# A change to a kernel

A Trainium2 kernel in raw Bass. Each change is traced through the code before it is run; then its result is given, and at the end why.

## The inputs

From the reference program:

~~~python
D_MODEL = 1024
BATCH = 1
SEQ = 256
DEPTH = 2
N_MIXERS = 2
N_SSD_LAYERS = (DEPTH + N_MIXERS - 1) // N_MIXERS
N_MLA_LAYERS = DEPTH // N_MIXERS
N_SUBLAYERS = 3
D_FF = 2816
FFN_RES_WEIGHT = 0.5
NORM_EPS = 1e-6
SSD_EXPAND = 2
D_INNER = SSD_EXPAND * D_MODEL
SSD_HEAD_DIM = 64
SSD_HEADS = D_INNER // SSD_HEAD_DIM
SSD_GROUPS = 8
SSD_HEADS_PER_GROUP = SSD_HEADS // SSD_GROUPS
SSD_STATE = 128
SSD_CONV = 5
SSD_CHUNK = 128
SSD_CONV_CH = D_INNER + 2 * SSD_GROUPS * SSD_STATE
SSD_IN = D_INNER + SSD_CONV_CH + 2 * SSD_HEADS
SSD_NORM_GROUP = D_INNER // SSD_GROUPS
MLA_HEADS = 16
MLA_Q_LORA = 384
MLA_KV_LORA = 256
MLA_NOPE = 64
MLA_ROPE = 32
MLA_V = 64
MLA_QK = MLA_NOPE + MLA_ROPE
MLA_IN = MLA_Q_LORA + MLA_KV_LORA + MLA_ROPE
ROPE_THETA = 10000.0
ATTN_Q_BLOCK = 128
MAX_POS_OFFSET = 1024
MIX_WIDTH = D_MODEL
RWKV_WIDTH = MIX_WIDTH // 2
HEAD_SIZE = 64
RWKV_HEADS = RWKV_WIDTH // HEAD_SIZE
DECAY_LORA = 64
AAA_LORA = 64
MV_LORA = 32
GATE_LORA = 128
def setup_inputs(seed=0):
    out = dict(first_inputs(seed))
    for name, value in second_inputs(seed + 1).items():
        if name != "x":
            out[name + "_2"] = value
    return out
def setup_inputs(seed=0):
    import zlib
    import numpy as np
    out = dict(_drawn_inputs(seed))
    spreads = {}
    factors = {'ssd_conv_b': 4.225,
     'ssd_d': 7.223,
     'mla_q_norm_g': 8.0,
     'mla_kv_norm_g': 4.238,
     'mla_q_head_g': 8.0,
     'mla_k_head_g': 8.0,
     'ada_b_2': 5.023,
     'ln1_g_2': 8.0,
     'w_up_2': 64.0,
     'a0_2': 6.565,
     'a_up_2': 7.354,
     'vres_down_2': 8.0,
     'vres_mu_2': 8.0,
     'vres_v0_2': 34.729,
     'vres_up_2': 8.0,
     'k_k_2': 64.0,
     'k_a_2': 8.0,
     'r_k_2': 7.165,
     'lnx_g_2': 64.0,
     'lnx_b_2': 64.0,
     'pool_scale_2': 64.0,
     'ln2_g_2': 64.0,
     'lnf_g_2': 31.035,
     'w0_2': 8.0,
     'peer_q_2': 4.028,
     'peer_keys_2': 4.54,
     'peer_u_2': 4.454,
     'peer_v_2': 3.638}
    for name, (base, spread) in spreads.items():
        noise = np.random.default_rng([zlib.crc32(name.encode()), seed]).standard_normal(out[name].shape)
        drawn = base * np.exp(spread * noise) if base else spread * noise
        out[name] = jnp.asarray(drawn.astype(out[name].dtype))
    for name, factor in factors.items():
        out[name] = (out[name] * factor).astype(out[name].dtype)
    return out
~~~

## The kernel

This version passes the check below. Parts that the changes do not touch are left out, as marked.

~~~python
from contextlib import ExitStack
import numpy as np
import concourse.bass as bass
from concourse import mybir
F32 = mybir.dt.float32
BF16 = mybir.dt.bfloat16
I32 = mybir.dt.int32
U32 = mybir.dt.uint32
ALU = mybir.AluOpType
ACT = mybir.ActivationFunctionType
AX = mybir.AxisListType
P = 128
D = 1024
T = 256
DT = D // P
TT = T // P
FF = 2816
FT = FF // P
# ... lines 19 to 22 left out
MH, NOPE, ROPE, QK, MV = 16, 64, 32, 96, 64
# ... lines 24 to 26 left out
CH = 16
NCH = T // CH
GN_EPS = 64e-5
# ... lines 30 to 35 stand in the diff
    def add(name, count):
# ... lines 37 to 59 stand in the diff
BASE, NBLOCKS = stream_plan()
COLS = {}
def _cols():
    n = 0
    for name, k in [
        ("c", 8), ("c_2", 8), ("norm_g", 48), ("b_mod", 144), ("ada_b", 96), ("ln1", 16), ("ln2", 16), ("lnf", 8),
# ... lines 66 to 73 left out
NCOLS = _cols()
CONSTS = {}
def _consts():
    n = 0
    for name, k in [("ident", P), ("ones", P), ("iota", P), ("half", P), ("mask4", 4 * P), ("maskn", 2 * P),
                    ("restart", T), ("recip", 4 * T), ("rope", QK), ("causal", 2 * P)]:
        CONSTS[name] = (n, k)
        n += k
    return n
# ... lines 83 to 89 stand in the diff
    "ssd_exp", "ssd_m", "ssd_y", "ssd_yev", "ssd_yz", "ssd_ysq", "ssd_ysum", "ssd_ysqrt", "ssd_yn",
    "mla_w", "mla_latsq", "mla_latsum", "mla_latsqrt", "mla_lat", "mla_proj", "mla_pev", "mla_kpe", "mla_sq",
    "mla_sum", "mla_sqrt", "mla_qkn", "mla_rot", "mla_rope", "mla_angr", "mla_ang", "mla_logit", "mla_max", "mla_exp",
    "mla_prob", "mla_pt", "mla_pts", "mla_o", "mla_oev",
    "rw_w", "rw_shift", "rw_lo", "rw_lora", "rw_gates", "rw_vres", "rw_vresa", "rw_kksq", "rw_kksum", "rw_kksqrt",
    "rw_ld", "rw_exps", "rw_feat", "rw_zeroed", "rw_tr", "rw_trev", "rw_mat", "rw_matev", "rw_neu", "rw_neuev",
    "rw_x", "rw_xev", "rw_pq", "rw_pqev", "rw_gh", "rw_ghev", "rw_zy", "rw_zyev", "rw_step", "rw_state",
    "rw_y", "rw_yall", "rw_mean", "rw_cent", "rw_zpad", "rw_var", "rw_sd", "rw_bonus", "rw_bon", "rw_mix", "rw_pool", "rw_pl",
# ... lines 98 to 109 stand in the diff
        h = sb("h", [P, DT, T])
        vfirst = sb("vfirst", [P, 4, T])
        cols = sb("cols", [P, NCOLS])
        kept = sb("kept", [P, KEPT])
        ident, ones, iota, half = (kept[:, i * P:(i + 1) * P] for i in range(4))
# ... lines 115 to 121 stand in the diff
        PS = ctx.enter_context(nc.psum_tensor("psum", [P, 8, 512], F32))
        acc = PS[:, 4:8, :].rearrange("p b (s t) -> p (b s) t", s=2)
        sil = work[:, 0:1024].rearrange("p (b t) -> p b t", b=4)
        gat = work[:, 1024:2048].rearrange("p (b t) -> p b t", b=4)
        SQ = AR[:, 120:128, :]
        ATF = AR[:, 0:FT, :]
        def col(name, k=0, n=1):
            return cols[:, COLS[name] + k:COLS[name] + k + n]
        def const(name):
            s, n = CONSTS[name]
            return consts_d[:, s:s + n]
# ... lines 133 to 138 left out
        EV, n_ev = {}, 0
        for name, count in (("ssd_z", ZT), ("ssd_xbc", XBCT), ("ssd_dt", 1), ("mla_in", 6), (("mix_in", 0), 18),
                            (("peer_q", 0), 16), (("mix_in", 1), 19), (("peer_q", 1), 16)):
# ... lines 142 to 147 stand in the diff
        DTF, AF, SF, AUX = (AR[0:64, 80 + i, :] for i in range(4))
        NST = AR[:, 84, 0:128].rearrange("p (a b) -> p a b", a=TT)
        DTT = AR[:, 84, 128:256].rearrange("p (a b) -> p a b", a=TT)
# ... lines 151 to 158 left out
        IDB = ctx.enter_context(nc.sbuf_tensor("ident_bf16", [P, P], BF16))
# ... lines 160 to 171 left out
        STAT = AR[:, 30, :]
# ... lines 173 to 219 left out
        block = ctx.enter_context(nc.Block())
        @block.sync
        def _(sp):
            sp.dma_start(cols[:, :], cols_d).then_inc(sem["loads"], 16)
            sp.dma_start(x[:, :, :], x_d).then_inc(sem["loads"], 16)
            sp.dma_start(kept[:, :], consts_d[:, 0:KEPT]).then_inc(sem["loads"], 16)
            for s in range(RING):
                sp.dma_start(ring[:, s, :], stream[s]).then_inc(slot_full[s], 16)
            full = (NBLOCKS - RING) // RING
            with sp.Fori(0, full) as i:
                for s in range(RING):
                    sp.wait_ge(sem["block_used"], i * RING + (s + 1))
                    sp.dma_start(ring[:, s, :], stream[i * RING + (s + RING)]).then_inc(slot_full[s], 16)
            for n in range((full + 1) * RING, NBLOCKS):
                sp.wait_ge(sem["block_used"], n - RING + 1)
                sp.dma_start(ring[:, n % RING, :], stream[n]).then_inc(slot_full[n % RING], 16)
            sp.wait_ge(sem["out_ready"], DT)
            sp.dma_start(out_d, h[:, :, :]).then_inc(sem["out_done"], 16)
            sp.wait_ge(sem["out_done"], 16)
        @block.tensor
        def _(pe):
# ... lines 241 to 260 stand in the diff
                    mm = pe.matmul(PS[:, 2, 0:T], ones, SQ[:, d, :], start=(d == 0), stop=(d == DT - 1))
                mm.then_inc(sem["norm_sum"], 1)
            def h_in(s):
# ... lines 264 to 267 left out
            def add_rows(w, rhs):
                for d in range(DT):
                    mm = pe.matmul(acc[:, d, :], w[:, d, :], rhs, start=False, stop=False, skip_group_check=True)
                return mm
            def ffn(s, f):
                h_in(s)
                base = BASE["ffn", f]
                def pair(n, k, i):
                    for half_ in range(2):
                        w = arrived(base + n + half_, i)
                        if half_ == 0:
                            pe.wait_ge(sem["ffn_a"], i * 4 + (FT * f + k - 1 + PRIME - 2))
                        for d in range(DT):
                            mm = pe.matmul(PS[:, k % 2, half_ * T:(half_ + 1) * T], w[:, d, :], h[:, d, :],
                                           start=(d == 0), stop=(d == DT - 1))
                        mm.then_inc(sem["block_used"], 1)
                with pe.Fori(0, FT // 4) as i:
                    for k in range(4):
                        pair(2 * k, k, i)
                for k in range(FT // 4 * 4, FT):
                    pair(2 * k, k, 0)
                open_acc()
                rows = base + 2 * FT
                with pe.Fori(0, FT // 8) as i:
                    for k in range(8):
                        w = arrived(rows + k, i)
                        pe.wait_ge(sem["ffn_a"], i * 8 + (FT * f + k + 1 + PRIME - 2))
                        add_rows(w, ATF[:, i * 8 + k, :]).then_inc(sem["block_used"], 1)
                for k in range(FT // 8 * 8, FT):
                    w = arrived(rows + k)
                    pe.wait_ge(sem["ffn_a"], FT * f + k + 1 + PRIME - 2)
                    add_rows(w, ATF[:, k, :]).then_inc(sem["block_used"], 1)
            def project(first, count, ev, width=P, rows=0):
                if ev + PRIME > 0:
                    pe.wait_ge(sem["proj_evac"], ev + PRIME)
                def one(k, i):
                    w = arrived(first + k, i)
                    pe.wait_ge(sem["proj_evac"], i * 8 + (ev + k - 1 + PRIME))
                    for d in range(DT):
                        mm = pe.matmul(PS[rows:rows + width, k % 2, 0:T], w[:, d, 0:width],
                                       h[:, d, :], start=(d == 0), stop=(d == DT - 1))
                    mm.then_inc(sem["block_used"], 1)
                if count // 8:
                    with pe.Fori(0, count // 8) as i:
# ... lines 312 to 315 left out
            def out_project(first, rhs, ktiles=8):
                for d in range(DT):
                    for b in range(ktiles // 8):
                        w = arrived(first + d * (ktiles // 8) + b)
                        for k in range(8):
                            mm = pe.matmul(acc[:, d, :], w[:, k, :], rhs(8 * b + k), start=(b == 0 and k == 0),
                                           stop=(b == ktiles // 8 - 1 and k == 7))
                        mm.then_inc(sem["block_used"], 1)
            def ssd():
                h_in(1)
                b0 = BASE["ssd_in"]
# ... lines 327 to 383 left out
                for g in range(SSD_GROUPS):
                    pe.wait_ge(sem["ssd_ysq"], 1)
                    for j in range(2):
                        mm = pe.matmul(acc[:, g, :], ones, AR[:, 16 + 2 * g + j, :], start=(j == 0), stop=(j == 1))
                mm.then_inc(sem["ssd_ysum"], 1)
                pe.wait_ge(sem["ssd_yn"], ZT)
                out_project(BASE["ssd_out"], lambda k: Y[:, k, :], 16)
            def mla():
                h_in(4)
                b0 = BASE["mla_in"]
                project(b0, 5, EV["mla_in"])
                w = arrived(b0 + 5)
                pe.wait_ge(sem["proj_evac"], EV["mla_in"] + 5 + PRIME)
                for d in range(DT):
                    mm = pe.matmul(PS[64:96, 1, 0:T], w[:, d, 0:ROPE], h[:, d, :], start=(d == 0), stop=(d == DT - 1))
                mm.then_inc(sem["block_used"], 1)
                pe.wait_ge(sem["mla_latsq"], 1)
                for k in range(3):
                    pe.matmul(PS[:, 1, 0:T], ones, SQM[:, k, :], start=(k == 0), stop=(k == 2))
                for k in range(2):
                    mm = pe.matmul(PS[:, 1, T:2 * T], ones, SQM[:, 3 + k, :], start=(k == 0), stop=(k == 1))
# ... lines 405 to 428 left out
                for n in range(16):
# ... lines 430 to 432 left out
                    pe.matmul(PS[0:QK, n % 2, :], ones[0:QK, 0:QK], flat(SQM[0:QK, 2 * (n % 8):2 * (n % 8) + 2, :]),
# ... lines 434 to 477 left out
                out_project(BASE["mla_out"], lambda k: OT[:, k, :])
            def rwkv(l):
                h_in(6 + 2 * l)
                project(BASE["mix_in", l], 18, EV["mix_in", l])
                if l == 1:
                    w = arrived(BASE["mix_in", 1] + 18)
                    pe.wait_ge(sem["proj_evac"], EV["mix_in", 1] + 18 + PRIME)
                    for d in range(DT):
                        mm = pe.matmul(PS[0:32, 0, 0:T], w[:, d, 0:32], h[:, d, :], start=(d == 0), stop=(d == DT - 1))
                    mm.then_inc(sem["block_used"], 1)
# ... lines 488 to 493 left out
                for m in range(4):
                    pe.matmul(acc[:, m, :], WUP[64:128, m * P:(m + 1) * P], LO[64:128, :], start=True, stop=True)
                for m in range(4):
                    mm = pe.matmul(acc[:, 4 + m, :], GUP[:, m * P:(m + 1) * P], GD, start=True, stop=True)
# ... lines 498 to 635 left out
                out_project(BASE["mix_out", l], lambda k: YR[:, k, :] if k < 4 else PL[:, k - 4, :])
            def peer(l):
                h_in(7 + 2 * l)
                project(BASE["peer_q", l], 16, EV["peer_q", l])
# ... lines 640 to 658 left out
                with pe.Fori(0, T // 8) as i:
# ... lines 660 to 668 left out
                base = BASE["uv", l]
                def down(n, j, i):
                    w = arrived(base + n, i)
                    pe.wait_ge(sem["pe_gelu"], i * 4 + (NK * l + j - 1 + PRIME))
                    for d in range(DT):
                        mm = pe.matmul(PS[:, j % 2, 0:T], w[:, d, :], h[:, d, :], start=(d == 0), stop=(d == DT - 1))
                    mm.then_inc(sem["block_used"], 1)
                def up(n, j, i):
                    w = arrived(base + n, i)
                    pe.wait_ge(sem["pe_gated"], i * 4 + (NK * l + j + 1 + PRIME))
                    add_rows(w, gat[:, j % 4, :]).then_inc(sem["block_used"], 1)
                down(0, 0, 0)
                whole = (NK - 1) // 4
                with pe.Fori(0, whole) as i:
                    for k in range(4):
                        down(1 + 2 * k, k + 1, i)
                        up(2 + 2 * k, k, i)
                for j in range(4 * whole, NK - 1):
# ... lines 687 to 704 stand in the diff
        def _(act):
            chain = [0]
            def link(ins):
                chain[0] += 1
                ins.then_inc(sem["act_chain"], 1)
                act.wait_ge(sem["act_chain"], chain[0])
            def ready(n, i=0):
                act.wait_ge(sem["block_used"], i * RING + (n + 1))
            def norm_squares(s):
                for d in range(DT):
                    if s:
                        act.wait_ge(sem["x_upd"], 8 * (s - 1) + d + 1)
                    act.activation(SQ[:, d, :], x[:, d, :], ACT.Square).then_inc(sem["norm_sq"], 1)
                act.wait_ge(sem["norm_var"], s + 1)
                act.activation(rs[:, :], rv[:, :], ACT.Sqrt).then_inc(sem["norm_sqrt"], 1)
# ... lines 720 to 726 stand in the diff
                def gate(k, i):
                    act.wait_ge(sem["block_used"], i * 8 + (base + 2 * k + 2))
                    act.activation(sil[:, k % 4, :], PS[:, k % 2, 0:T], ACT.Silu).then_inc(sem["ffn_silu"], 1)
                with act.Fori(0, FT // 4) as i:
                    for k in range(4):
                        gate(k, i)
                for k in range(FT // 4 * 4, FT):
                    gate(k, 0)
            def ssd():
                b0 = BASE["ssd_in"]
                with act.Fori(0, ZT // 8) as i:
                    for k in range(8):
                        ready(b0 + k, i)
                        act.activation(Z[:, i * 8 + k, :], PS[:, k % 2, 0:T], ACT.Silu)\
                           .then_inc(sem["proj_evac"], 1)
                with act.Fori(0, XBCT // 8) as i:
                    for k in range(8):
                        ready(b0 + ZT + k, i)
# ... lines 745 to 747 left out
                        act.activation(AR[:, i * 8 + (16 + k), :], CVA[:, k % 4, :], ACT.Silu,
                                       bias=cols[:, bass.ds(i * 8 + (COLS["conv_b"] + k), 1)], scale=1.0)\
                           .then_inc(sem["conv_silu"], 1)
                ready(b0 + ZT + XBCT)
                act.activation(AUX, PS[0:64, 0, 0:T], ACT.Abs, bias=col("dt_bias")[0:64, :], scale=1.0)
                act.activation(DTF, PS[0:64, 0, 0:T], ACT.Relu, bias=col("dt_bias")[0:64, :], scale=1.0)\
                   .then_inc(sem["proj_evac"], 1)
                act.wait_ge(sem["proj_evac"], EV["ssd_dt"] + 1 + PRIME)
                link(act.activation(eps[0:64, 2:3], col("a_log")[0:64, :], ACT.Exp))
                act.activation(AUX, AUX, ACT.Exp, scale=-1.0).then_inc(sem["ssd_abs"], 1)
# ... lines 758 to 764 left out
                act.activation(flat(NST), PS[:, 0, 0:P], ACT.Copy, scale=-1.0)
# ... lines 766 to 770 left out
                for n in range(2 * SSD_HEADS):
# ... lines 772 to 776 left out
                    act.activation(EXB[:, n % 2, 0:T], PS[:, n % 2, 0:T], ACT.Exp, bias=NST[:, u, main:main + 1], scale=1.0)
                    act.activation(EXB[:, n % 2, T:T + P], PS[:, n % 2, T:T + P], ACT.Exp, bias=NST[:, u, other:other + 1],
                                   scale=1.0).then_inc(sem["ssd_exp"], 1)
# ... lines 780 to 783 left out
            def mla():
                b0 = BASE["mla_in"]
                for k in range(5):
                    ready(b0 + k)
                    act.activation(AR[:, 24 + k, :], PS[:, k % 2, 0:T], ACT.Copy)\
                       .then_inc(sem["proj_evac"], 1)
                ready(b0 + 5)
# ... lines 791 to 824 left out
                for n in range(MH + 1):
                    if n < MH:
# ... lines 827 to 829 left out
                        for q in range(TT):
                            e = act.activation(PROB[:, n % 2, q, :], PS[:, n % 2, q * T:(q + 1) * T], ACT.Exp,
                                               bias=STAT[:, 8 * n + 2 + q:8 * n + 3 + q], scale=QK ** -0.5,
# ... lines 833 to 840 left out
            def rwkv(l):
                first, shifted = BASE["mix_in", l], 14 * l
                act.wait_ge(sem["rw_zpad"], l + 1)
                for n in range(18 + l):
                    ready(first + n)
# ... lines 846 to 859 left out
                for m in range(4):
                    e = act.activation(LD[:, m, :], PS[:, m // 2, (m % 2) * T:(m % 2 + 1) * T], ACT.Sigmoid,
                                       bias=col("w0", 4 * l + m), scale=1.0)
                e.then_inc(sem["rw_gates"], 1)
                for m in range(4):
                    e = act.activation(AA[:, m, :], acc[:, m, :], ACT.Sigmoid, bias=col("a0", 4 * l + m), scale=1.0)
                e.then_inc(sem["rw_gates"], 1)
                act.activation(flat(GG), flat(acc[:, 4:8, :]), ACT.Copy).then_inc(sem["rw_gates"], 1)
                if l == 1:
                    act.wait_ge(sem["rw_vres"], 1)
                    for m in range(4):
                        e = act.activation(S0[:, m, :], PS[:, m // 2, (m % 2) * T:(m % 2 + 1) * T], ACT.Sigmoid,
                                           bias=col("vres_v0", m), scale=1.0)
# ... lines 873 to 877 left out
                act.activation(flat(EM), flat(LL), ACT.Exp, scale=-1.0)
# ... lines 879 to 881 left out
            def peer(l):
                for n in range(16):
                    ready(BASE["peer_q", l] + n)
# ... lines 885 to 895 left out
                with act.Fori(0, T // 8) as i:
                    for k in range(2):
                        act.wait_ge(sem["pe_w"], i * 2 + (64 * l + k + 1 + 2))
                        act.activation(WALL[:, bass.ds(i * 8 + 4 * k, 4), :].rearrange("p a b -> p (a b)"), PS[:, k, :], ACT.Copy)\
                           .then_inc(sem["pe_wev"], 1)
                base = BASE["uv", l]
                def gelu(j, i):
                    act.wait_ge(sem["block_used"], i * 8 + (base + max(1, 2 * j)))
# ... lines 904 to 906 left out
                with act.Fori(0, NK // 4 - 1) as i:
# ... lines 908 to 916 left out
            act.wait_ge(sem["inits"], 4)
            act.wait_ge(sem["loads"], 48)
            act.activation(cond[:, :], cols[:, 0:16], ACT.Silu).then_inc(sem["cond_ready"], 1)
            for s in range(NSUB):
# ... lines 921 to 932 left out
            norm_squares(NSUB)
        @block.vector
        def _(dve):
            chain = [0]
            def link(ins):
                chain[0] += 1
                ins.then_inc(sem["dve_chain"], 1)
                dve.wait_ge(sem["dve_chain"], chain[0])
            def ready(n):
                dve.wait_ge(sem["block_used"], n + 1)
            def inverse_root(r, v, t):
                link(dve.reciprocal(r, r))
# ... lines 945 to 974 stand in the diff
                def product(k, i):
                    dve.wait_ge(sem["ffn_silu"], i * 4 + (FT * f + k + 1))
# ... lines 977 to 988 stand in the diff
                    for k in range(8):
                        o = CVA[:, k % 4, :]
                        dve.wait_ge(sem["proj_evac"], i * 8 + (EV["ssd_xbc"] + k + 1 + PRIME))
                        dve.wait_ge(sem["conv_silu"], i * 8 + (k - 3 + PRIME))
                        for j in range(CONV):
                            w = cols[:, bass.ds(i * 40 + (cw + 5 * k + j), 1)]
                            src = PADS[:, k % 4, j:j + T]
                            if j == 0:
                                ins = dve.tensor_scalar(o, src, w, None, ALU.mult)
                            else:
                                dve.wait_ge(sem["conv_step"], i * 40 + (5 * k + j))
                                ins = dve.scalar_tensor_tensor(o, src, w, o, ALU.mult, ALU.add)
                            ins.then_inc(sem["conv_step"], 1)
# ... lines 1002 to 1019 left out
                def out_pair(p):
                    dve.wait_ge(sem["ssd_y"], 2 * p + 2)
                    dve.scalar_tensor_tensor(Y[:, p, :], XS[:, p, :], col("ssd_d", p), PS[:, 4 + p % 2, 0:T], ALU.mult, ALU.add)\
# ... lines 1023 to 1043 left out
                dve.tensor_scalar(flat(CM), flat(acc), 1.0 / 256, EPS, ALU.mult, ALU.add).then_inc(sem["ssd_var"], 1)
                dve.wait_ge(sem["ssd_ysqrt"], 1)
                inverse_root(flat(BM), flat(CM), flat(AR[:, 16:24, :]))
# ... lines 1047 to 1053 stand in the diff
                c3 = 2 * np.pi - c1 - c2
                pi = float(np.float32(np.pi))
                magic = 12582912.0
                link(dve.tensor_copy(ANG[:, 1, :], ANG[:, 0, :].bitcast(I32)))
                link(dve.tensor_scalar(ANG[:, 1, :], ANG[:, 1, :], col("freq")[0:QK, :], None, ALU.mult))
                link(dve.tensor_scalar(ANG[:, 2, :], ANG[:, 1, :], 1.0 / (2 * np.pi), magic, ALU.mult, ALU.add))
# ... lines 1060 to 1063 left out
                link(dve.tensor_scalar(ANG[:, 2, :], ANG[:, 1, :], np.pi / 2, None, ALU.add))
                link(dve.tensor_scalar(ANG[:, 3, :], ANG[:, 2, :], pi, -2 * np.pi, ALU.is_gt, ALU.mult))
# ... lines 1066 to 1072 left out
                for k in range(5):
                    e = dve.scalar_tensor_tensor(AR[:, 24 + k, :], AR[:, 24 + k, :], col("q_norm", k) if k < 3 else col("kv_norm", k - 3),
# ... lines 1075 to 1081 left out
                for n in range(16):
# ... lines 1083 to 1089 left out
                    dve.scalar_tensor_tensor(two, two, col("q_head" if n < 8 else "k_head")[0:QK, :], r, ALU.mult, ALU.mult)\
# ... lines 1091 to 1101 left out
                for n in range(MH + 3):
# ... lines 1103 to 1114 left out
                            e = dve.tensor_scalar(p, p, STAT[:, c + 6 + q:c + 7 + q], None, ALU.mult)
                        e.then_inc(sem["mla_prob"], 1)
                    if n >= 3 and n % 2 == 1 and (n - 3) // 2 < 8 and n - 3 < MH:
# ... lines 1118 to 1124 stand in the diff
                for n in list(range(14)) + [18] * l:
                    rows = 32 if n == 18 else P
                    z = ZPAD[0:rows, n % 4, :]
# ... lines 1128 to 1130 left out
                    mu = col("vres_mu")[0:32, :] if n == 18 else col("mu", 14 * l + n)
# ... lines 1132 to 1146 left out
                link(dve.tensor_scalar(flat(LD), flat(LD), -float(np.exp(-0.5)), None, ALU.mult))
# ... lines 1148 to 1225 left out
                for n in range(4, 8):
# ... lines 1227 to 1229 left out
                    dve.tensor_scalar(to[:, :, 0:64], src, col("even"), None, ALU.mult)
                    dve.tensor_scalar(to[:, :, 64:128], src, col("odd"), None, ALU.mult).then_inc(sem["rw_trev"], 1)
# ... lines 1232 to 1265 left out
                link(dve.tensor_tensor(YR, YR, bc(V4("lnx_g"), T), ALU.mult))
                link(dve.tensor_tensor(YR, YR, bc(V4("lnx_b"), T), ALU.add))
                link(dve.tensor_tensor(flat(YR), flat(YR), flat(S1), ALU.add))
# ... lines 1269 to 1275 stand in the diff
                link(e)
                for v, s, o, ix in groups:
                    dve.max_index(ix[:, 0:8], o[:, 0:8], v)
# ... lines 1279 to 1286 left out
            def peer(l):
# ... lines 1288 to 1324 left out
                with dve.Fori(0, T // 8) as i:
                    for k in range(2):
                        dve.wait_ge(sem["pe_w"], i * 2 + (64 * l + k - 1 + 2))
                        for j in range(4):
                            t = bass.ds(i * 8 + (4 * k + j), 1)
                            dve.tensor_scalar(OHI[:, k, j, :], iota, ijg[:, 0, t], ijg[:, 2, t], ALU.is_equal, ALU.mult)
                            e = dve.tensor_scalar(OHJ[:, k, j, :], iota, ijg[:, 1, t], None, ALU.is_equal)
                        e.then_inc(sem["pe_oh"], 1)
                with dve.Fori(0, NK // 4) as i:
# ... lines 1334 to 1345 stand in the diff
                    ssd()
                elif s == 4:
                    mla()
# ... lines 1349 to 1352 left out
            normed(NSUB)
        @block.gpsimd
        def _(pool):
            chain = [0]
            def link(ins):
# ... lines 1358 to 1363 stand in the diff
            pool.wait_ge(sem["aux_loads"], 16)
# ... lines 1365 to 1377 stand in the diff
                pool.dma_start(WUP, lora_d[l]).then_inc(sem["rw_w"], 16)
                pool.dma_start(GUP, gup_d[l]).then_inc(sem["rw_w"], 16)
                pool.dma_start(POOLW, pool_d[l]).then_inc(sem["rw_w"], 16)
                if l == 1:
                    pool.dma_start(VUP[0:32, :], vup_d).then_inc(sem["rw_w"], 16)
# ... lines 1383 to 1398 left out
                pool.wait_ge(sem["x_upd"], 8 * (7 + 2 * l))
                pool.dma_start(KEYS, keys_d[l]).then_inc(sem["pe_keys"], 16)
def _columns(v, n):
    return np.ascontiguousarray(v.reshape(n, P).T)
def _square(v):
    out = np.zeros((P, 1), np.float32)
    out[:v.size, 0] = v.reshape(-1)
    return out
def _blocks(w):
    k, n = w.shape
    m = -(-n // P)
    if m * P != n:
        w = np.concatenate([w, np.zeros((k, m * P - n), w.dtype)], axis=1)
    return w.reshape(k // 1024, 8, P, m, P).transpose(3, 0, 2, 1, 4).reshape(-1, P, 1024)
def _constants():
    c = np.zeros((P, NCONST), np.float32)
    i = np.arange(P)
    def put(name, v):
        s, n = CONSTS[name]
        c[:v.shape[0], s:s + n] = v
    put("ident", np.eye(P, dtype=np.float32))
    put("ones", np.ones((P, P), np.float32))
    put("iota", np.broadcast_to(i.astype(np.float32), (P, P)))
    put("half", (i[:, None] // HS == i[None, :] // HS).astype(np.float32))
    same = i[:, None] // CH == i[None, :] // CH
    strict = (same & (i[:, None] < i[None, :])).astype(np.float32)
    incl = (same & (i[:, None] <= i[None, :])).astype(np.float32)
    put("mask4", np.concatenate([strict, incl, strict, incl], axis=1))
    put("maskn", np.concatenate([strict.T, strict.T], axis=1))
    put("restart", np.broadcast_to((np.arange(T) % CH != 0).astype(np.float32), (P, T)))
    rope = np.zeros((QK, QK), np.float32)
    for j in range(ROPE // 2):
        rope[NOPE + ROPE // 2 + j, NOPE + j] = -1.0
        rope[NOPE + j, NOPE + ROPE // 2 + j] = 1.0
    put("rope", rope)
    put("causal", np.concatenate([np.where(i[:, None] <= i[None, :], 0, NEG), np.where(i[:, None] >= i[None, :], 0, NEG)],
                                 axis=1).astype(np.float32))
    pos = np.arange(1, T + 1, dtype=np.float32)
    put("recip", np.broadcast_to(np.concatenate([1.0 / np.minimum(pos, w) for w in (2, 4, 8, 16)]).astype(np.float32), (P, 4 * T)))
    return c
def kernel(**inputs):
    import concourse.bacc as bacc
# ... lines 1441 to 1463 stand in the diff
        put(("peer_q", l), _blocks(a["peer_q_2"][l]))
        b = BASE["uv", l]
        u = a["peer_u_2"][l].reshape(NK, NK, 8, P).transpose(1, 3, 2, 0).reshape(NK, P, 1024)
        v = a["peer_v_2"][l].reshape(NK, NK, D).transpose(1, 0, 2)
        stream[b] = u[0]
        stream[b + 1:b + 2 * NK - 1:2] = u[1:]
        stream[b + 2:b + 2 * NK - 1:2] = v[:-1]
        stream[b + 2 * NK - 1] = v[-1]
    freq = np.zeros(QK, np.float32)
    inv = (10000.0 ** (-np.arange(0, ROPE, 2, dtype=np.float32) / ROPE)).astype(np.float32)
    freq[NOPE:] = np.concatenate([inv, inv])
    parity = ((np.arange(P) // CH) % 2).astype(np.float32)
    parts = {
        "c": _columns(a["c"], 8), "c_2": _columns(a["c_2"], 8), "norm_g": _columns(a["norm_g"], 48),
        "b_mod": _columns(a["b_mod"], 144), "ada_b": _columns(a["ada_b_2"], 96), "ln1": _columns(a["ln1_g_2"], 16),
        "ln2": _columns(a["ln2_g_2"], 16), "lnf": _columns(a["lnf_g_2"], 8), "dt_bias": _square(a["ssd_dt_bias"]),
        "a_log": _square(a["ssd_a_log"]),
        "conv_w": a["ssd_conv_w"][0].reshape(CONV, XBCT, P).transpose(2, 1, 0).reshape(P, XBCT * CONV),
        "conv_b": _columns(a["ssd_conv_b"], XBCT), "ssd_d": _columns(np.repeat(a["ssd_d"][0], 64), ZT),
# ... lines 1483 to 1487 left out
        "vres_mu": _square(a["vres_mu_2"]), "vres_v0": _columns(a["vres_v0_2"], 4), "freq": _square(freq),
        "even": 1.0 - parity[:, None], "odd": parity[:, None],
    }
# ... lines 1491 to 1497 stand in the diff
        "w_ukv": ukv,
        "keys": a["peer_keys_2"].reshape(2, 16, NK, P).transpose(0, 3, 1, 2),
        "pool_w": a["pool_w_2"].transpose(0, 2, 1, 3).reshape(2, P, 512),
        "lora_up": np.concatenate([a["w_up_2"], a["a_up_2"]], axis=1),
        "gate_up": a["g_up_2"], "vres_up": a["vres_up_2"][0],
    }
    arrays = {k: np.ascontiguousarray(v) for k, v in arrays.items()}
    nc = bacc.Bacc("TRN2", target_bir_lowering=False, num_devices=1)
    aps = [nc.dram_tensor(k, v.shape, mybir.dt.from_np(v.dtype), kind="ExternalInput").ap() for k, v in arrays.items()]
    out = nc.dram_tensor("out", (P, DT, T), F32, kind="ExternalOutput").ap()
    build(nc, *aps, out)
    r = run(nc, [arrays], core_ids=[0])
    return np.ascontiguousarray(r.results[0]["out"].transpose(2, 1, 0).reshape(1, T, D))
~~~

## The check

Each version is built for the chip and then run in the instruction-level simulator with its race detector on. The run must end, and the outputs must be finite and agree with the reference within bounds. A version can fail by a data race, a semaphore race, a deadlock, NaN or inf, wrong values, a read of memory that it has not written, or a refusal by the build. The simulator fills memory that was never written with NaN and refuses most reads of bytes that still belong to an earlier tile.

## Change 1, to the kernel above

~~~diff
--- before.py
+++ after.py
@@ -30,6 +30,8 @@
 PH, NK, TOPK = 8, 128, 16
 NSUB = 10
 RING = 8
+MOD_GROUPS = {0: (1, 2), 2: (3, 4, 5), 3: (6, 7), 5: (8, 9)}
+MOD_RING = 4
 NEG = -1e30
 def stream_plan():
     base, n = {}, 0
@@ -37,23 +39,19 @@
         nonlocal n
         base[name] = n
         n += count
+    add("mod0", 24)
     for i in range(2):
-        add(("mod", 3 * i), 24)
         add(("ffn", 2 * i), 3 * FT)
-        add(("mod", 3 * i + 1), 24)
         if i == 0:
             add("ssd_in", ZT + XBCT + 1)
             add("ssd_out", 2 * DT)
         else:
             add("mla_in", 6)
             add("mla_out", DT)
-        add(("mod", 3 * i + 2), 24)
         add(("ffn", 2 * i + 1), 3 * FT)
     for l in range(2):
-        add(("mod", 6 + 2 * l), 24)
         add(("mix_in", l), 18 + l)
         add(("mix_out", l), DT)
-        add(("mod", 7 + 2 * l), 24)
         add(("peer_q", l), 2 * PH)
         add(("uv", l), 2 * NK)
     return base, n
@@ -83,7 +81,7 @@
 NCONST = _consts()
 KEPT = 4 * P
 SIGNALS = (
-    "block_used", "loads", "aux_loads", "inits", "cond_ready", "mod_cols",
+    "block_used", "loads", "aux_loads", "inits", "cond_ready", "mod_acc", "mod_sum", "mod_cols",
     "norm_sq", "norm_sum", "norm_var", "ssd_var", "mla_latvar", "mla_var", "rw_kkvar", "rw_gnvar", "norm_sqrt", "norm_scaled", "h_ready", "x_upd",
     "ffn_silu", "ffn_a", "proj_evac", "act_chain", "dve_chain", "pool_chain", "out_done", "out_ready",
     "conv_step", "conv_silu", "ssd_pads", "ssd_abs", "ssd_w", "ssd_ln", "ssd_dt", "ssd_tr", "ssd_xtok", "ssd_cb", "ssd_cb_sb", "ssd_seg",
@@ -98,12 +96,13 @@
     "pe_keys", "pe_q", "pe_sc", "pe_scev", "pe_top", "pe_exp", "pe_sm", "pe_tr", "pe_ijg",
     "pe_oh", "pe_w", "pe_wev", "pe_gelu", "pe_gated", "pe_acc",
 )
-def build(nc, stream, cols_d, consts_d, x_d, pos_d, wuq_d, wukv_d, keys_d, pool_d, lora_d, gup_d, vup_d, out_d):
+def build(nc, stream, mods, cols_d, consts_d, x_d, pos_d, wuq_d, wukv_d, keys_d, pool_d, lora_d, gup_d, vup_d, out_d):
     with ExitStack() as ctx:
         def sb(name, shape, dt=F32):
             return ctx.enter_context(nc.sbuf_tensor(name, shape, dt))
         sem = {n: ctx.enter_context(nc.semaphore(n)) for n in SIGNALS}
         slot_full = [ctx.enter_context(nc.semaphore(f"slot_full_{i}")) for i in range(RING)]
+        mod_full = [ctx.enter_context(nc.semaphore(f"mod_full_{i}")) for i in range(MOD_RING)]
         ring = sb("ring", [P, RING, 1024])
         AR = sb("arena", [P, 128, 256])
         x = sb("x", [P, DT, T])
@@ -115,7 +114,7 @@
         zeros = sb("zeros", [P, 512], BF16)
         eps = sb("eps", [P, 4])
         cond = sb("cond", [P, 16])
-        modc = sb("modc", [P, 24])
+        modc = sb("modc", [P, NSUB, 24])
         rs, rv, rt = (sb(n_, [P, T]) for n_ in ("rs", "rv", "rt"))
         work = sb("work", [P, 2048])
         ijg = sb("ijg", [P, 3, T])
@@ -142,6 +141,8 @@
             EV[name] = n_ev
             n_ev += count
         PRIME = 4
+        MODSUM = AR[:, 66:102, :].rearrange("p a b -> p (a b)").rearrange("p (n k) -> p n k", n=9)
+        MODRING = [AR[:, a:a + 4, :].rearrange("p a b -> p (a b)") for a in (22, 26, 106, 110)]
         Z, XS, BM, CM = AR[:, 0:16, :], AR[:, 16:32, :], AR[:, 32:40, :], AR[:, 40:48, :]
         XTOK = AR[:, 48:64, :].rearrange("p (a b) t -> p a (b t)", a=TT)
         Y = AR[:, 64:80, :]
@@ -241,20 +242,17 @@
             def arrived(n, i=0):
                 pe.wait_ge(slot_full[n % RING], (i + (n // RING + 1)) * 16)
                 return ring[:, n % RING, :].rearrange("p (k c) -> p k c", k=8)
-            def mod_columns(s):
+            def mod_columns(s, j):
                 if s == 0:
-                    pe.wait_ge(sem["cond_ready"], 1)
+                    pe.wait_ge(sem["block_used"], 24)
                 else:
+                    pe.wait_ge(sem["mod_acc"], 24 * s)
+                if s:
                     pe.wait_ge(sem["mod_cols"], s)
-                base = BASE["mod", s]
-                c0 = 0 if s < 6 else 8
-                with pe.Fori(0, 3) as i:
-                    for k in range(8):
-                        w = arrived(base + k, i)
-                        for d in range(DT):
-                            mm = pe.matmul(PS[:, 3, bass.ds(i * 8 + k, 1)], w[:, d, :], cond[:, c0 + d:c0 + d + 1],
-                                           start=(d == 0), stop=(d == DT - 1))
-                        mm.then_inc(sem["block_used"], 1)
+                for m in range(24):
+                    mm = pe.matmul(PS[:, 3, j * 24 + m:j * 24 + m + 1], MODSUM[:, 3 * j + m // 8, m % 8 * P:(m % 8 + 1) * P],
+                                   ones[:, 0:1], start=True, stop=True)
+                mm.then_inc(sem["mod_sum"], 1)
             def norm_sum(s):
                 for d in range(DT):
                     pe.wait_ge(sem["norm_sq"], 8 * s + d + 1)
@@ -687,18 +685,25 @@
                     down(1 + 2 * j, j + 1, 0)
                     up(2 + 2 * j, j, 0)
                 up(2 * NK - 1, NK - 1, 0)
+            def begin(s):
+                group = (0,) if s == 0 else MOD_GROUPS.get(s - 1, ())
+                if group:
+                    mod_columns(group[0], 0)
+                norm_sum(s)
+                for j in range(1, len(group)):
+                    mod_columns(group[j], j)
+                if len(group) > 1:
+                    pe.wait_ge(sem["mod_cols"], group[-1] + 1)
             pe.wait_ge(sem["inits"], 4)
             pe.wait_ge(sem["loads"], 48)
             for i in range(2):
                 for s, stage in ((3 * i, lambda: ffn(3 * i, 2 * i)), (3 * i + 1, ssd if i == 0 else mla),
                                  (3 * i + 2, lambda: ffn(3 * i + 2, 2 * i + 1))):
-                    mod_columns(s)
-                    norm_sum(s)
+                    begin(s)
                     stage()
             for l in range(2):
                 for s, stage in ((6 + 2 * l, rwkv), (7 + 2 * l, peer)):
-                    mod_columns(s)
-                    norm_sum(s)
+                    begin(s)
                     stage(l)
             norm_sum(NSUB)
         @block.scalar
@@ -720,7 +725,7 @@
             def shift(s):
                 for d in range(DT):
                     act.wait_ge(sem["norm_scaled"], 8 * s + d + 1)
-                    act.activation(h[:, d, :], h[:, d, :], ACT.Identity, bias=modc[:, d:d + 1], scale=1.0)\
+                    act.activation(h[:, d, :], h[:, d, :], ACT.Identity, bias=modc[:, s, d:d + 1], scale=1.0)\
                        .then_inc(sem["h_ready"], 1)
             def ffn(f):
                 base = BASE["ffn", f]
@@ -945,30 +950,51 @@
                 link(dve.scalar_tensor_tensor(t, r, -0.5, v, ALU.mult, ALU.mult))
                 link(dve.tensor_tensor(t, t, r, ALU.mult))
                 link(dve.scalar_tensor_tensor(r, t, 1.5, r, ALU.add, ALU.mult))
-            def mod_columns(s):
-                if s:
-                    dve.wait_ge(sem["x_upd"], 8 * s)
-                ready(BASE["mod", s] + 23)
+            def first_products():
+                dve.wait_ge(sem["cond_ready"], 1)
+                for n in range(24):
+                    t, d = divmod(n, 8)
+                    dve.wait_ge(slot_full[n % RING], (n // RING + 1) * 16)
+                    w, out = ring[:, n % RING, :], MODSUM[:, t, :]
+                    if d == 0:
+                        ins = dve.tensor_scalar(out, w, cond[:, 0:1], None, ALU.mult)
+                    else:
+                        dve.wait_ge(sem["block_used"], n)
+                        ins = dve.scalar_tensor_tensor(out, w, cond[:, d:d + 1], out, ALU.mult, ALU.add)
+                    ins.then_inc(sem["block_used"], 1)
+            def mod_products(f, d, t):
+                first = 24 * (MOD_GROUPS[f][0] - 1)
+                c, slot, out = cond[:, (0 if f < 3 else 8) + d:][:, 0:1], MODRING[d % MOD_RING], MODSUM[:, t, :]
+                dve.wait_ge(mod_full[d % MOD_RING], t * 32 + (first // MOD_RING + d // MOD_RING + 1) * 16)
+                if d == 0:
+                    ins = dve.tensor_scalar(out, slot, c, None, ALU.mult)
+                else:
+                    dve.wait_ge(sem["mod_acc"], t * 8 + (first + d))
+                    ins = dve.scalar_tensor_tensor(out, slot, c, out, ALU.mult, ALU.add)
+                ins.then_inc(sem["mod_acc"], 1)
+            def mod_columns(s, j):
+                dve.wait_ge(sem["mod_sum"], s + 1)
                 bias = col("b_mod", 24 * s, 24) if s < 6 else col("ada_b", 24 * (s - 6), 24)
                 g = col("norm_g", 8 * s, 8) if s < 6 else col("ln1" if s % 2 == 0 else "ln2", 8 * ((s - 6) // 2), 8)
-                dve.tensor_tensor(modc[:, :], PS[:, 3, 0:24], bias, ALU.add).then_inc(sem["mod_cols"], 1)
+                m = modc[:, s, :]
+                dve.tensor_tensor(m, PS[:, 3, 24 * j:24 * j + 24], bias, ALU.add).then_inc(sem["mod_cols"], 1)
                 dve.wait_ge(sem["mod_cols"], s + 1)
-                link(dve.scalar_tensor_tensor(modc[:, 8:16], modc[:, 8:16], 1.0, g, ALU.add, ALU.mult))
+                link(dve.scalar_tensor_tensor(m[:, 8:16], m[:, 8:16], 1.0, g, ALU.add, ALU.mult))
                 if s in (0, 2, 3, 5):
-                    link(dve.tensor_scalar(modc[:, 16:24], modc[:, 16:24], 0.5, None, ALU.mult))
+                    link(dve.tensor_scalar(m[:, 16:24], m[:, 16:24], 0.5, None, ALU.mult))
             def normed(s):
                 dve.wait_ge(sem["norm_sum"], s + 1)
                 dve.tensor_scalar(rv[:, :], PS[:, 2, 0:T], 1.0 / D, EPS, ALU.mult, ALU.add).then_inc(sem["norm_var"], 1)
                 dve.wait_ge(sem["norm_sqrt"], s + 1)
                 inverse_root(rs[:, :], rv[:, :], rt[:, :])
                 for d in range(DT):
-                    g = modc[:, 8 + d:9 + d] if s < NSUB else col("lnf", d)
+                    g = modc[:, s, 8 + d:9 + d] if s < NSUB else col("lnf", d)
                     dve.scalar_tensor_tensor(h[:, d, :], x[:, d, :], g, rs[:, :], ALU.mult, ALU.mult)\
                        .then_inc(sem["norm_scaled" if s < NSUB else "out_ready"], 1)
-            def residual(last):
+            def residual(s, last):
                 for d in range(DT):
                     ready(last(d | 1))
-                    dve.scalar_tensor_tensor(x[:, d, :], acc[:, d, :], modc[:, 16 + d:17 + d], x[:, d, :], ALU.mult, ALU.add)\
+                    dve.scalar_tensor_tensor(x[:, d, :], acc[:, d, :], modc[:, s, 16 + d:17 + d], x[:, d, :], ALU.mult, ALU.add)\
                        .then_inc(sem["x_upd"], 1)
             def ffn(f):
                 base = BASE["ffn", f]
@@ -977,12 +1003,18 @@
                     dve.wait_ge(sem["block_used"], i * 8 + (base + 2 * k + 2))
                     dve.tensor_tensor(ATF[:, i * 4 + k, :], sil[:, k % 4, :], PS[:, k % 2, T:2 * T], ALU.mult)\
                        .then_inc(sem["ffn_a"], 1)
+                s = (0, 2, 3, 5)[f]
                 with dve.Fori(0, FT // 4) as i:
                     for k in range(4):
                         product(k, i)
+                        mod_products(s, 2 * k, i)
+                        mod_products(s, 2 * k + 1, i)
                 for k in range(FT // 4 * 4, FT):
                     product(k, 0)
-                residual(lambda d: base + 3 * FT - 1)
+                with dve.Fori(FT // 4, 3 * len(MOD_GROUPS[s])) as t:
+                    for d in range(8):
+                        mod_products(s, d, t)
+                residual(s, lambda d: base + 3 * FT - 1)
             def ssd():
                 cw = COLS["conv_w"]
                 with dve.Fori(0, XBCT // 8) as i:
@@ -1047,7 +1079,7 @@
                 for k in range(ZT):
                     dve.scalar_tensor_tensor(Y[:, k, :], Y[:, k, :], col("ssd_g", k), BM[:, k // 2, :], ALU.mult, ALU.mult)\
                        .then_inc(sem["ssd_yn"], 1)
-                residual(lambda d: BASE["ssd_out"] + 2 * d + 1)
+                residual(1, lambda d: BASE["ssd_out"] + 2 * d + 1)
             def mla():
                 dve.wait_ge(sem["mla_w"], 64)
                 c1, c2 = 6.28125, 1.93500518798828125e-3
@@ -1118,7 +1150,7 @@
                         p = (n - 3) // 2
                         dve.wait_ge(sem["mla_o"], 2 * p + 2)
                         dve.tensor_copy(OT[:, p, :], PS[:, 4 + p % 2, 0:T]).then_inc(sem["mla_oev"], 1)
-                residual(lambda d: BASE["mla_out"] + d)
+                residual(4, lambda d: BASE["mla_out"] + d)
             def rwkv(l):
                 shifted = 14 * l
                 V4 = lambda name: col(name, 4 * l, 4)
@@ -1269,7 +1301,7 @@
                 dve.wait_ge(sem["rw_pl"], l + 1)
                 dve.tensor_tensor(PL, PS[:, 6:8, :].rearrange("p a (b t) -> p (a b) t", b=2), bc(V4("pool_scale"), T), ALU.mult)
                 dve.tensor_tensor(flat(YR), flat(YR), flat(GG), ALU.mult).then_inc(sem["rw_mix"], 1)
-                residual(lambda d: BASE["mix_out", l] + d)
+                residual(6 + 2 * l, lambda d: BASE["mix_out", l] + d)
             def top16(groups):
                 for v, s, o, ix in groups:
                     e = dve.max(o[:, 0:8], v)
@@ -1334,12 +1366,17 @@
                     for k in range(4):
                         dve.wait_ge(sem["pe_gelu"], i * 4 + (NK * l + k + 1 + PRIME))
                         dve.tensor_tensor(gat[:, k, :], sil[:, k, :], WALL[:, :, i * 4 + k], ALU.mult).then_inc(sem["pe_gated"], 1)
-                residual(lambda d: BASE["uv", l] + 2 * NK - 1)
+                residual(7 + 2 * l, lambda d: BASE["uv", l] + 2 * NK - 1)
             dve.wait_ge(sem["inits"], 4)
             dve.wait_ge(sem["loads"], 48)
+            first_products()
             for s in range(NSUB):
-                mod_columns(s)
+                group = (0,) if s == 0 else MOD_GROUPS.get(s - 1, ())
+                if group:
+                    mod_columns(group[0], 0)
                 normed(s)
+                for j in range(1, len(group)):
+                    mod_columns(group[j], j)
                 if s in (0, 2, 3, 5):
                     ffn((0, 2, 3, 5).index(s))
                 elif s == 1:
@@ -1358,6 +1395,18 @@
                 chain[0] += 1
                 ins.then_inc(sem["pool_chain"], 1)
                 pool.wait_ge(sem["pool_chain"], chain[0])
+            def mod_loads(f):
+                if f == 0:
+                    pool.wait_ge(sem["inits"], 4)
+                else:
+                    pool.wait_ge(sem["x_upd"], 8 * f)
+                first, blocks = 24 * (MOD_GROUPS[f][0] - 1), 24 * len(MOD_GROUPS[f])
+                for slot in range(MOD_RING):
+                    pool.dma_start(MODRING[slot], mods[first + slot]).then_inc(mod_full[slot], 16)
+                with pool.Fori(0, blocks // MOD_RING - 1) as i:
+                    for slot in range(MOD_RING):
+                        pool.wait_ge(sem["mod_acc"], i * MOD_RING + (first + slot + 1))
+                        pool.dma_start(MODRING[slot], mods[i * MOD_RING + (first + slot + MOD_RING)]).then_inc(mod_full[slot], 16)
             pool.memset(zeros[:, :], 0.0).then_inc(sem["inits"], 1)
             pool.memset(AR[:, 101:106, :].rearrange("p a b -> p (a b)"), 0.0).then_inc(sem["inits"], 1)
             pool.dma_start(CMASK, const("causal")).then_inc(sem["aux_loads"], 16)
@@ -1365,13 +1414,17 @@
             pool.tensor_copy(CMB, CMASK).then_inc(sem["inits"], 1)
             pool.wait_ge(sem["loads"], 48)
             pool.tensor_copy(IDB[:, :], ident).then_inc(sem["inits"], 1)
+            mod_loads(0)
             pool.wait_ge(sem["x_upd"], 16)
             pool.dma_start(WUQ, wuq_d).then_inc(sem["mla_w"], 16)
             pool.dma_start(WUKV, wukv_d).then_inc(sem["mla_w"], 16)
             pool.dma_start(RPM, const("rope")[0:QK, :]).then_inc(sem["mla_w"], 16)
             pool.dma_start(ANG[:, 0, :].bitcast(I32), pos_d[0:1, :].to_broadcast([QK, T])).then_inc(sem["mla_w"], 16)
+            mod_loads(2)
+            mod_loads(3)
             pool.wait_ge(sem["proj_evac"], EV["mla_in"] + 6 + PRIME)
             pool.tensor_copy(KH[64:96, :, :], rep(KPE[64:96, :], MH)).then_inc(sem["mla_kpe"], 1)
+            mod_loads(5)
             for l in range(2):
                 pool.wait_ge(sem["x_upd"], 8 * (6 + 2 * l))
                 pool.dma_start(RC, consts_d[:, CONSTS["mask4"][0]:CONSTS["mask4"][0] + RCN]).then_inc(sem["rw_w"], 16)
@@ -1441,23 +1494,22 @@
     from concourse.bass_utils import run_bass_kernel_spmd as run
     a = {k: np.asarray(v) for k, v in inputs.items()}
     stream = np.empty((NBLOCKS, P, 1024), np.float32)
+    mods = np.concatenate([a[n][i].reshape(DT, P, -1, D).transpose(2, 0, 1, 3).reshape(-1, P, D)
+                           for n in ("w_mod", "ada_w_2") for i in range(2)])
     def put(name, blocks):
         stream[BASE[name]:BASE[name] + len(blocks)] = blocks
     for i in range(2):
-        for s in range(3):
-            put(("mod", 3 * i + s), _blocks(a["w_mod"][i][:, s * 3072:(s + 1) * 3072]))
         for s in range(2):
             b = BASE["ffn", 2 * i + s]
             stream[b:b + 2 * FT:2] = _blocks(a["ffn_w_gate"][i, s])
             stream[b + 1:b + 2 * FT:2] = _blocks(a["ffn_w_up"][i, s])
             stream[b + 2 * FT:b + 3 * FT] = a["ffn_w_down"][i, s].reshape(FT, P, 1024)
+    put("mod0", mods[:24])
     put("ssd_in", _blocks(a["ssd_w_in"][0]))
     put("ssd_out", _blocks(a["ssd_w_out"][0]))
     put("mla_in", _blocks(a["mla_w_in"][0]))
     put("mla_out", _blocks(a["mla_w_out"][0]))
     for l in range(2):
-        for s in range(2):
-            put(("mod", 6 + 2 * l + s), _blocks(a["ada_w_2"][l][:, s * 3072:(s + 1) * 3072]))
         w = a["w_in_2"][l]
         put(("mix_in", l), _blocks(w if l == 0 else np.concatenate([w, a["vres_down_2"][0]], axis=1)))
         put(("mix_out", l), _blocks(a["w_out_2"][l]))
@@ -1491,7 +1543,7 @@
     cols = np.concatenate([parts[n] for n in COLS], axis=1).astype(np.float32)
     ukv = a["mla_w_ukv"][0].reshape(2, P, MH, 2, 64).transpose(1, 0, 3, 2, 4).reshape(P, 2, 2048)
     arrays = {
-        "stream": stream, "columns": cols, "constants": _constants(),
+        "stream": stream, "mod_weights": mods[24:], "columns": cols, "constants": _constants(),
         "x_in": a["x"][0].reshape(T, DT, P).transpose(2, 1, 0),
         "positions": a["positions"],
         "w_uq": a["mla_w_uq"][0].reshape(3, P, MH * QK).transpose(1, 0, 2),
~~~

### Trace

1. The diff in order.
- Constants: `MOD_GROUPS`, `MOD_RING = 4`. The stream plan keeps one "mod0" of 24 blocks.
- Semaphores: `mod_acc`, `mod_sum`, four `mod_full`. New DRAM input `mods`.
- `modc` becomes `[P, NSUB, 24]`. `MODSUM` is arena rows 66..101 and `MODRING` is rows 22..29 and 106..113.
- PE: `mod_columns(s, j)` reads MODSUM and writes PSUM bank 3. `begin(s)` replaces the old pair of calls.
- ACT: `shift` indexes `modc` by s.
- DVE: `first_products`, `mod_products`, `mod_columns(s, j)`, an interleaved ffn loop and indexed residuals.
- Pool: `mod_loads(0)`, `(2)`, `(3)`, `(5)`.
- Host: `mods` array, with `mods[:24]` in the stream and `mods[24:]` separate.

2. Host layout. `reshape(DT, P, -1, D).transpose(2, 0, 1, 3)` gives, per w_mod layer, 9 x 8 = 72 blocks. Each ada layer of two sublayers gives 6 x 8 = 48. The total is 240 = 24 x 10, and sublayer s starts at 24s. With `mods[24:]`, the start is 24(s-1), which equals `first` for the group's first sublayer: 0, 48, 120, 168. Block 8t+d holds input rows 128d+p and output columns 1024t onward. Column d of `cond` holds the same inputs. Groups f=0 and f=2 cover s=1..5 and take offset 0; f=3 and f=5 cover 6..9 and take offset 8. This matches the old `c0`.

3. Arithmetic. `MODSUM[p, t, :]` is the sum over d of w*c. PE contracts over p against `ones[:, 0:1]`. Column m uses tile `3*j + m//8`, slice m%8. Hence m=23, j=2 reads tile 8, the last. The output column is 71, well inside bank 3's 512. Each matmul has start and stop, so clearing the bank's bits while leaving its data, as the Trainium skill's PSUM page states, harms no finished column.

4. `first_products`. n=0 waits `slot_full[0]` 16. n=1 waits `block_used` 1, and n=8 (d=0) starts tile 1 with no read of its output. n=23 waits slot 7 at 48 and `block_used` 23. SP refills slot 0 at `block_used` 1, after DVE's read. Could PE raise `block_used` early and meet a DVE wait? PE's `mod_columns(0, 0)` first waits for 24, so all first 24 increments are DVE's. ffn's base is 24, and the slot arithmetic follows from `n // RING`.

5. DMA ring. In `mod_loads(0)`, `blocks`=48: four loads, then 11 trips of four, giving 48. Trip 0 slot 0 waits `mod_acc` 1 and loads block 4. Trip 10 slot 3 waits 44 and loads block 47. DVE for f=0, t=5, d=7 waits `mod_full[3]` at 160+32 = 192, and slot 3's twelfth load reaches 192. For f=2, t=8, d=7: 256 + (12+1+1)*16 = 480. Cumulative blocks on slot 3 are 12+18 = 30, and 30 x 16 = 480. Each reload follows a DVE read that itself awaited the previous load, so no two loads share a semaphore in flight.

6. DVE chain. d=1 waits `t*8 + first + 1`, the completion of d=0; d=7 waits seven past the tile's start. The first ffn loop covers t=0..4; the tail `Fori(FT // 4, 3 * len)` covers t=5 for pairs and 5..8 for the triple. `mod_acc` ends at 48, 120, 168, 216, which equal the next `first` and PE's `24 * s` waits for the last member of each group (s=2, 5, 7, 9).

7. s=1 enters with group (1, 2): columns of 1, norm, columns of 2, then PE waits `mod_cols` 3 before ssd. DVE has the same order. s=0 takes (0,), s=3 takes (3, 4, 5), s=4 takes (6, 7), s=6 takes (8, 9); the others are empty. The counters run 1..10 in order. PE waits `mod_cols` s before each write to bank 3, and DVE waits `mod_sum` s+1 before its read, so the bank is never shared at once. DVE waits for the group's last `mod_sum` before entering any ffn that rewrites MODSUM.

8. Removed waits. The old DVE `mod_columns` waited `x_upd` 8s and the last mod block. Is x now read stale in `normed`? `norm_sum` s+1 requires eight ACT squares, each behind `x_upd` for its d. PE reaches `norm_sum` after the whole previous stage, so the overwrite of h is also ordered. `modc` has a row per sublayer, with links after its in-place edits, so ACT's `shift` reads a finished row through `norm_scaled`.

9. Deadlock. DVE in ffn needs Pool's loads. Pool reaches `mod_loads(0)` after `inits` and `loads`, (2) after `x_upd` 16, and (3) after 24. It finishes (3) during sublayer 3, before MLA needs `mla_kpe`. (5) waits 40, and its blocks are consumed in sublayer 5. No cycle appears.

10. Arena overlaps. ATF is rows 0..21, SQ 120..127 and STAT row 30. The ring misses them. The zeroed rows 101..105 meet MODSUM only at row 101, tile 8, first used in sublayer 2 after SSD; f=0 reaches row 89 only. Y at 64..79 and DTF, AF, SF, AUX at 80..83 are written after PE's columns of 1 and 2. The addresses of WUQ, WUKV, ANG, RPM, CMB and RC lie in left-out lines. MLA's operands arrive at `x_upd` 16 and would coexist with MODSUM. The rows outside ATF, ring, STAT, MODSUM and SQ are 31..65, 102..105 and 114..119. WUQ needs 18 rows and WUKV 16, so they fit in 31..65.

11. Rwkv loads. Pool issues RC, WUP, GUP and POOLW at `x_upd` 48, while PE in `begin(6)` may still read MODSUM rows 66..89 for sublayers 8 and 9. Does any target fall there? The deciding addresses are left out, so this remains an unshown risk and not a finding.

12. Legality and space. DVE takes SBUF tensors with a [P, 1] scalar, all 128 partitions. Pool touches no PSUM. `modc` grows by 864 bytes per partition, and six semaphores are added.

13. Forecast. No printed line breaks an order, count or value. The riskiest shown access is PE's rewrite of bank 3 within a group, closed by `pe.wait_ge(sem["mod_cols"], s)`. The residual doubt is an arena overlap in the left-out lines, which would surface as a data race. A pass is the more likely result.

Verdict before the run: it passes the check (chance of passing: 70 in 100).

### Result

The version passed the check.

## Why change 1 passed

A near version failed with a data race:

~~~text
PsumBankConflict: PSUM bank conflict (core 0): DVE READ(psum) and the earlier PE WRITE(psum) both use PSUM bank 3, partitions 0-31, and nothing orders them: the earlier instruction is PE instruction #2133 and engine DVE is only synchronized with PE instructions through #2124.
Prior Instruction I-2018 :  PE Matmult out=[dt.float32@psum_set+1592:[[4096, 128], [1, 1]]] in=[dt.float32@kept_set+128:[[512, 128], [1, 1]], dt.float32@arena_set+24064:[[32768, 128], [1, 128]]] start_tensor_calc=True stop_tensor_calc=True tile_size=(128, 128) tile_position=(0, 0) 
[cut]
~~~

From that version to this one:

~~~diff
--- before.py
+++ after.py
@@ -248,5 +248,5 @@
                 else:
                     pe.wait_ge(sem["mod_acc"], 24 * s)
-                if s and j < 2:
+                if s:
                     pe.wait_ge(sem["mod_cols"], s)
                 for m in range(24):
@@ -689,10 +689,10 @@
                 group = (0,) if s == 0 else MOD_GROUPS.get(s - 1, ())
                 if group:
-                    mod_columns(s, 0)
+                    mod_columns(group[0], 0)
                 norm_sum(s)
                 for j in range(1, len(group)):
-                    mod_columns(s + j, j)
+                    mod_columns(group[j], j)
                 if len(group) > 1:
-                    pe.wait_ge(sem["mod_cols"], s + len(group))
+                    pe.wait_ge(sem["mod_cols"], group[-1] + 1)
             pe.wait_ge(sem["inits"], 4)
             pe.wait_ge(sem["loads"], 48)
@@ -1374,8 +1374,8 @@
                 group = (0,) if s == 0 else MOD_GROUPS.get(s - 1, ())
                 if group:
-                    mod_columns(s, 0)
+                    mod_columns(group[0], 0)
                 normed(s)
                 for j in range(1, len(group)):
-                    mod_columns(s + j, j)
+                    mod_columns(group[j], j)
                 if s in (0, 2, 3, 5):
                     ffn((0, 2, 3, 5).index(s))
~~~

The easiest break is PSUM bank 3 inside one group. Each sublayer's 24 sums use different columns, `j * 24 + m`, but all lie in one bank. PE may start the next member only after DVE has read the previous one. `if s:` before `pe.wait_ge(sem["mod_cols"], s)` keeps that for every member; DVE's `mod_sum` wait covers the other direction.

The near version had `if s and j < 2:`, so the third member skipped the wait. Only (3, 4, 5) has one. The other lines of that diff play no part in this message: at s=3, `s + j` and `group[j]` name the same sublayers. They differ at s=4 and s=6, where the near version would have formed the columns of 4, 5 and 6, 7 instead of 6, 7 and 8, 9, a separate fault. In the message `psum_set+1592` is 56 past the bank's start at 1536, which is j=2, m=8. `arena_set+24064` is 7168 past MODSUM's start at 16896: tile 7, slice 0, as `3 * j + m // 8` gives. The ninth matmul of that member is #2133, and the previous member ended at #2124, the last one DVE is synchronized with. So the DVE read is, very likely, sublayer 4's `PS[:, 3, 24 * j:24 * j + 24]` at j=1.

The deciding rule is the message's: two engines in one bank and partitions need an order. The Trainium skill's PSUM page agrees, and says disjoint columns do not help. Here `mod_cols` 5 must come before sublayer 5's matmuls.

The trace in hindsight. Step 7 decided it: "PE waits `mod_cols` s before each write to bank 3, and DVE waits `mod_sum` s+1 before its read". Step 13 named the same line as the riskiest access, and the near version's run confirms that choice. One false detail, in step 6: 48, 120, 168, 216 "equal the next `first`". That holds for 48, 120 and 168; after 216 there is no next group, though PE's waits do match all four. Steps 10 and 11 rested on left-out arena addresses, for WUQ, WUKV, ANG, RC and the lora loads. The pass settles those doubts for the simulator; on a chip they are not run.

To carry over. When several results are packed into different columns of one PSUM bank and handed from PE to DVE in turn, check that every member, the last of the longest group included, waits for the previous member's read.
